# A change to a kernel

A Trainium2 kernel in Tile. Each change is traced through the code before it is run; then its result is given, and at the end why.

## The inputs

From the reference program:

~~~python
D_MODEL = 1024
BATCH = 1
SEQ = 256
DEPTH = 1
GRID_W = 64
CTX_LEN = 256
HEAD_DIM = 64
N_HEADS = 16
N_KV_HEADS = 4
GROUP = N_HEADS // N_KV_HEADS
ATTN_W = N_HEADS * HEAD_DIM
KV_W = N_KV_HEADS * HEAD_DIM
WINDOW = 128
ATTN_BLOCK = 128
ATTN_SCALE = HEAD_DIM ** -0.5
ROPE_BASE = 10000.0
ROPE_PAIRS = HEAD_DIM // 4
POOL_WINDOWS = (2, 4, 8, 16)
N_POOL_GROUPS = len(POOL_WINDOWS)
POOL_W = D_MODEL
POOL_GROUP_W = POOL_W // N_POOL_GROUPS
IN_W = ATTN_W + 2 * KV_W + POOL_W + 2 * D_MODEL
SPLIT_POINTS = (ATTN_W, ATTN_W + KV_W, ATTN_W + 2 * KV_W,
                ATTN_W + 2 * KV_W + POOL_W, ATTN_W + 2 * KV_W + POOL_W + D_MODEL)
N_EXPERTS = 32
TOP_K = 4
D_FF = D_MODEL
SWIGLU_ALPHA = 1.702
SWIGLU_LIMIT = 7.0
EXPERT_BLOCK = 128
NORM_EPS = 1e-5
NEG_INF = -1e30
EPS = 1e-6
ROPE_THETA = 10000.0
NSA_HEADS = 8
NSA_KV_GROUPS = 2
NSA_GROUP = NSA_HEADS // NSA_KV_GROUPS
NSA_WIDTH = NSA_HEADS * HEAD_DIM
KV_WIDTH = NSA_KV_GROUPS * HEAD_DIM
CMP_BLOCK = 32
def setup_inputs(seed=0):
    out = dict(first_inputs(seed))
    for name, value in second_inputs(seed + 1).items():
        if name != "x":
            out[name + "_2"] = value
    for name, value in third_inputs(seed + 2).items():
        if name != "x":
            out[name + "_3"] = value
    return out
def setup_inputs(seed=0):
    import zlib
    import numpy as np
    out = dict(_drawn_inputs(seed))
    spreads = {}
    factors = {'attn_sink': 8.0}
    for name, (base, spread) in spreads.items():
        noise = np.random.default_rng([zlib.crc32(name.encode()), seed]).standard_normal(out[name].shape)
        drawn = base * np.exp(spread * noise) if base else spread * noise
        out[name] = jnp.asarray(drawn.astype(out[name].dtype))
    for name, factor in factors.items():
        out[name] = (out[name] * factor).astype(out[name].dtype)
    return out
~~~

## The kernel

This version passes the check below. Parts that the changes do not touch are left out, as marked.

~~~python
from itertools import chain
import numpy as np
import concourse.bass as bass
from concourse import mybir
from concourse.bass import ds
F32 = mybir.dt.float32
F32R = mybir.dt.float32r
U32 = mybir.dt.uint32
I32 = mybir.dt.int32
AF = mybir.ActivationFunctionType
ALU = mybir.AluOpType
AX = mybir.AxisListType
PSUM = bass.MemoryType.PSUM
P = 128
NEG = -1e30
MOE_RING = 8
T = 256
D = 1024
class Ctx:
    pass
def bcast_rows(ap1d, n=P):
    return ap1d.unsqueeze(0).broadcast_to([n, ap1d.shape[-1]])
def in_turn(*gens, rounds=None):
    live = list(gens)
    while live and rounds != 0:
        rounds = rounds and rounds - 1
        for g in list(live):
            for _ in range(g[1]):
                if next(g[0], live) is live:
                    live.remove(g)
                    break
def step(gen, n):
    for _ in range(n):
        next(gen, None)
def body(tc, A, out, stages=("b1", "moe", "b2", "peer", "b3"), dbg=None):
    nc = tc.nc
    dbg = dbg or {}
    uid = [0]
    def nm(s):
        uid[0] += 1
        return f"{s}_{uid[0]}"
    class Pool:
        def __init__(self, name, bufs=1, nb=None, **k):
            self.nb = nb or {}
            if k.get("space") is None:
                k["reuse_waits"] = "tile"
            self.cm = tc.tile_pool(name=name, bufs=bufs, **k)
        def __enter__(self):
            self.p = self.cm.__enter__()
            return self
        def __exit__(self, *a):
            return self.cm.__exit__(*a)
        def __call__(self, tag, shape, dt=F32, bufs=None):
            bufs = self.nb.get(tag, bufs)
            kw = {} if bufs is None else {"bufs": bufs}
            return self.p.tile(list(shape), dt, tag=tag, name=nm(tag), **kw)
    mm = nc.tensor.matmul
    with Pool("cst") as cst, Pool("ring", bufs=5) as ring, Pool("psum", nb={"ps": 4, "pd": 3, "pa": 1}, space=PSUM) as psp:
        def pst():
            return psp("ps", [P, 512])
        def psd():
            return psp("pd", [P, 512])
        def psa():
            return psp("pa", [P, 512])
        K = Ctx()
        K.ring = ring
        K.flip = 0
        K.pending = None
        K.ahead = {}
        K.waiting = []
        ident = cst("ident", [P, P])
        nc.sync.dma_start(ident, A["c_ident"])
        cols = cst("cols", [P, A["p_cols"].shape[1]])
        nc.sync.dma_start(cols, A["p_cols"])
        x = cst("x", [P, 2, D])
        nc.sync.dma_start(x, A["x"].rearrange("(a p) d -> p a d", p=P))
        mhalf = cst("mhalf", [P, 4])
        nc.vector.memset(mhalf, -0.5)
        ones = cst("ones", [P, P])
        nc.vector.memset(ones, 1.0)
        mods = {}
        def col(name):
            o, n = COLS[name]
            return cols[:, o : o + n]
        def load(src):
            sh = src.shape
            n = 1
            for s in sh[1:]:
                n *= s
            v = K.ring("w", [P, 2048])[0 : sh[0], 0:n]
            if len(sh) == 3:
                v = v.rearrange("p (k n) -> p k n", k=sh[1])
            elif len(sh) == 4:
                v = v.rearrange("p (a b n) -> p a b n", a=sh[1], b=sh[2])
            nc.sync.dma_start(v, src)
            return v
        def load8(src):
            return [load(src[:, 4 * h : 4 * h + 4, :]) for h in range(2)]
        def split(pool, raw, n, eng=None):
            h = pool("wh", [P, 1024], F32R)[:, 0:n]
            l = pool("wl", [P, 1024], F32R)[:, 0:n]
            nc.scalar.copy(h, raw)
            K.flip += 1
            eng = eng or (nc.gpsimd if K.flip % 4 == 0 else nc.vector)
            eng.tensor_tensor(l, raw, h.bitcast(F32), ALU.subtract)
            return h, l
        def dense_steps(pool, hTs, halves, n=512, k0=0, kt=8):
            ps = [(psd if i < 2 else pst)() for i in range(2 * len(hTs))]
            def at(kk):
                raw = halves[kk // 4]
                raw = raw[kk % 4 // 2] if isinstance(raw, list) else raw[:, kk % 4 : kk % 4 + 2, :]
                raw = raw.rearrange("p k n -> p (k n)")
                wh, wl = split(pool, raw, 2 * n)
                for i, (hh, hl) in enumerate(hTs):
                    for a in range(2):
                        o = ps[2 * i + a][:, 0:n]
                        for m, (h, w) in enumerate(((hh, wh), (hl, wh), (hh, wl))):
                            for k in range(2):
                                ins = mm(o, h[:, kk - k0 + k, a * P : (a + 1) * P], w[:, k * n : (k + 1) * n],
                                         start=(kk == k0 and m == 0 and k == 0), stop=(kk == k0 + kt - 2 and m == 2 and k == 1))
                later(ins)
            return ps, at
        def dense(pool, hTs, halves, n=512, k0=0, kt=8):
            ps, at = dense_steps(pool, hTs, halves, n, k0, kt)
            for kk in range(k0, k0 + kt, 2):
                at(kk)
            return ps
        def dense_T(pool, hT, halves, psd=psd):
            ps = [psd(), psd()]
            hh, hl = hT
            for kk in range(0, 8, 2):
                raw = halves[kk // 4][:, kk % 4 : kk % 4 + 2, :].rearrange("p k n -> p (k n)")
                wh, wl = split(pool, raw, 1024)
                for n2 in range(2):
                    for m, (h, w) in enumerate(((hh, wh), (hl, wh), (hh, wl))):
                        for k in range(2):
                            for n in range(2):
                                c = k * 512 + (2 * n2 + n) * P
                                mm(ps[n2][:, n * T : (n + 1) * T], w[:, c : c + P], h[:, kk + k, :],
                                   start=(kk == 0 and m == 0 and k == 0 and n == 0), stop=(kk == 6 and m == 2 and k == 1), skip_group_check=True)
            return ps
        def ada_start(pool, names):
            cpad = pool("cpad", [P, 8, 32])
            nc.gpsimd.memset(cpad, 0.0)
            for j, n in enumerate(names):
                c = col(n)
                t = pool("silu", [P, 8], bufs=2)
                nc.scalar.activation(t, c, AF.Tanh, scale=0.5)
                nc.vector.tensor_scalar(t, t, 0.5, 0.5, ALU.mult, ALU.add)
                nc.vector.tensor_tensor(cpad[:, :, j], t, c, ALU.mult)
            return cpad
        def ada(pool, cpad, wdram, chunks, mod, nvec, bname, psd=psd):
            for c in chunks:
                w = load8(wdram[c])
                ps = psd()
                for j in range(2):
                    for g in range(4):
                        k = 2 * g + j
                        mm(ps[32 * g : 32 * g + 32], cpad[:, k, :], w[k // 4][:, k % 4, :], start=(j == 0), stop=(j == 1), tile_position=(0, 32 * g))
                r = pool("b2", [P, 512])
                nc.scalar.copy(r, ps)
                pt = psd()
                for b in range(4):
                    nc.tensor.transpose(pt[:, b * P : (b + 1) * P], r[:, b * P : (b + 1) * P], ident)
                pv = pt.rearrange("p (b g v) -> p b g v", b=4, g=4)
                for v in range(nvec):
                    m = lambda t: t[:, 0:16].rearrange("p (s k) -> p s k", s=2)[:, :, 2 * c : 2 * c + 2]
                    d = m(mod[:, v, :])
                    nc.vector.tensor_reduce(d, pv[:, :, :, v].rearrange("p (s k) g -> p s k g", s=2), AX.X, ALU.add)
                    nc.vector.tensor_tensor(d, d, m(col(bname)), ALU.add)
        def silu(t, name):
            c = col(name)
            nc.scalar.activation(t, c, AF.Tanh, scale=0.5)
            nc.vector.tensor_scalar(t, t, 0.5, 0.5, ALU.mult, ALU.add)
            nc.vector.tensor_tensor(t, t, c, ALU.mult)
            return t
        def later(ins=None, turns=2):
            for e in list(K.waiting):
                e[1] += 1
                if ins is None:
                    e[0]()
                elif e[1] >= turns:
                    with K.tc.issue_after(ins.ins):
                        e[0]()
                else:
                    continue
                K.waiting.remove(e)
        def ada_group(pool, sv, src, g4, mod, bname, ws=(), tag="aacc", wtag=None):
            def reduced(acc, h):
                ps = psa()
                for c in range(2):
                    mm(ps[32 * c : 32 * c + 32], ones[:, 0:32], acc[:, c * 512 : (c + 1) * 512], start=True, stop=True, tile_position=(0, 32 * c))
                r = acc[0:64, 0:512]
                nc.scalar.copy(r, ps[0:64])
                pt = psa()
                for b in range(4):
                    nc.tensor.transpose(pt[:, b * 64 : (b + 1) * 64], r[:, b * P : (b + 1) * P], ident[0:64, 0:64])
                pv = pt[:, 0:256].rearrange("p (b c v) -> p c b v", b=4, c=2)
                m = lambda t: t[:, 16 * g4 + 8 * h : 16 * g4 + 8 * h + 8].rearrange("p (c b) -> p c b", c=2)
                nc.vector.tensor_tensor(m(mod[:, 0, :]), pv[:, :, :, 0], m(col(bname)), ALU.add)
            for i in range(8):
                h, k = i // 4, 2 * (i % 4)
                if i < len(ws):
                    w = [ws[i][:, 0, :], ws[i][:, 1, :]]
                elif wtag is None:
                    w = load(src[:, k : k + 2, h * 1024 : (h + 1) * 1024])
                    w = [w[:, 0, :], w[:, 1, :]]
                else:
                    w = [pool(wtag, [P, 1024]) for _ in range(2)]
                    for j in range(2):
                        nc.sync.dma_start(w[j], src[:, k + j, h * 1024 : (h + 1) * 1024])
                    yield
                if k == 0:
                    later()
                    acc = pool(tag, [P, 1024])
                t = w[0] if k else acc
                nc.scalar.activation(t, w[0], AF.Copy, scale=sv[:, k : k + 1])
                nc.vector.scalar_tensor_tensor(t, w[1], sv[:, k + 1 : k + 2], t, ALU.mult, ALU.add)
                if k:
                    (nc.vector if k == 6 else nc.gpsimd).tensor_tensor(acc, acc, t, ALU.add)
                if k == 6:
                    K.waiting.append([lambda acc=acc, h=h: reduced(acc, h), 0])
                if wtag is None:
                    yield
        def gate_rows(pool, tag, gcol, psd=psd, g=None):
            g = pool(tag, [P, D]) if g is None else g
            for h in range(2):
                ps = psd()
                for k in range(4):
                    d = pool("diag", [P, P], bufs=2)
                    nc.vector.tensor_scalar(d, ident, gcol[:, 4 * h + k : 4 * h + k + 1], None, ALU.mult)
                    mm(ps[:, k * P : (k + 1) * P], ones, d, start=True, stop=True)
                nc.scalar.copy(g[:, h * 512 : (h + 1) * 512], ps)
            return g
        def rms_stats(pool, src, n, eps, tag="rs"):
            m = len(src)
            r = pool(tag + "_r", [P, m], bufs=2)
            for i, s in enumerate(src):
                j = pool("b4", [P, n])
                v = pool(tag + "_v", [P, 2], bufs=3)
                if i % 2 == 0:
# ... lines 242 to 247 left out
        def scaled(pool, xt, eps, tag, xs=None):
            r = rms_stats(pool, [xt[:, 0, :], xt[:, 1, :]], D, eps)
            xs = pool(tag, [P, 2, D]) if xs is None else xs
            nc.vector.tensor_scalar(xs[:, 0, :], xt[:, 0, :], r[:, 0:1], None, ALU.mult)
            nc.scalar.activation(xs[:, 1, :], xt[:, 1, :], AF.Copy, scale=r[:, 1:2])
            return r, xs
        def normed(pool, eps, tag):
# ... lines 255 to 261 left out
            for a in range(2):
                j = pool("b4", [P, D])
                nc.scalar.activation(j, x[:, a, :], AF.Square, accum_out=v[:, a : a + 1])
                nc.vector.tensor_tensor(xg[:, a, :], x[:, a, :], gb, ALU.mult)
                j = pool("b4", [P, D])
                if a:
                    nc.scalar.activation(j, xg[:, a, :], AF.Square, accum_out=v[:, 2 + a : 3 + a])
# ... lines 269 to 275 left out
            def finish():
                with K.tc.issue_after(ins.ins):
                    nc.vector.tensor_scalar(v[:, 0:2], v[:, 0:2], 1.0 / D, eps1, ALU.mult, ALU.add)
                nc.gpsimd.tensor_tensor(v[:, 0:2], v[:, 0:2], mhalf[:, 0:2], ALU.pow)
                nc.vector.tensor_scalar(x[:, 0, :], xg[:, 0, :], v[:, 0:1], None, ALU.mult)
                nc.scalar.activation(x[:, 1, :], xg[:, 1, :], AF.Copy, scale=v[:, 1:2])
            return xs, finish
        def transposed(src, ks, use):
            for k2 in ks[::2]:
                pt = pst()
                for k in (k2, k2 + 1):
                    for a in range(2):
                        nc.tensor.transpose(pt[:, (k - k2) * T + a * P : (k - k2) * T + (a + 1) * P], src[:, a, k * P : (k + 1) * P], ident)
                use(k2, pt)
        def to_T(src, dst, nk=8, scale=1.0):
            def use(k, pt):
                d = dst[:, k : k + 2, :].rearrange("p k t -> p (k t)")
                if (k // 2) % 2 == 0:
                    nc.scalar.activation(d, pt, AF.Copy, scale=scale)
                else:
                    nc.vector.tensor_scalar(d, pt, scale, None, ALU.mult)
            transposed(src, range(nk), use)
        def mod_T(src, dst, gs):
            def use(k2, pt):
                for k in (k2, k2 + 1):
                    t = pt[:, (k - k2) * T : (k - k2 + 1) * T]
                    if k % 2 == 0:
                        nc.scalar.activation(dst[:, k, :], t, AF.Copy, scale=gs[:, k : k + 1])
                    else:
                        nc.vector.tensor_scalar(dst[:, k, :], t, gs[:, k : k + 1], None, ALU.mult)
            transposed(src, range(8), use)
# ... lines 307 to 330 left out
        def gmod(pool, tag, g, sc):
            t = pool(tag, [P, 8])
            nc.vector.scalar_tensor_tensor(t, sc, 1.0, g, ALU.add, ALU.mult)
            return t
        def residual(pool, ps, gate, a, n0, n):
            t = pool("b2", [P, 512])
            nc.vector.tensor_tensor(t[:, 0:n], ps[:, 0:n], gate[:, n0 : n0 + n], ALU.mult)
            nc.vector.tensor_tensor(x[:, a, n0 : n0 + n], x[:, a, n0 : n0 + n], t[:, 0:n], ALU.add)
        def row(pool, dram, tag="row"):
            t = pool(tag, [P, D])
            nc.sync.dma_start(t, bcast_rows(dram))
            return t
        def final_norm(pool, gb, eps, dst):
            r = rms_stats(pool, [x[:, 0, :], x[:, 1, :]], D, eps)
            for a in range(2):
                nc.vector.scalar_tensor_tensor(dst[:, a, :], x[:, a, :], r[:, a : a + 1], gb, ALU.mult, ALU.mult)
# ... lines 347 to 351 left out
        def settle():
            if K.pending:
                with Pool("end") as wp:
                    final_norm(wp, *K.pending, x)
                K.pending = None
        def show(n):
            if n in dbg:
                settle()
                nc.sync.dma_start(dbg[n].rearrange("(a p) d -> p a d", p=P), x)
# ... lines 361 to 396 left out
def rope(K, pool, src, dst_ap, nh, na, cosF, sinS):
    nc = K.nc
    hw = 64 // (2 * na)
    tA = pool("b4", [P, nh * 64])
    tB = pool("b4", [P, nh * 64])
    s3 = src.rearrange("p (h d) -> p h d", h=nh)
    nc.vector.tensor_tensor(tA.rearrange("p (h d) -> p h d", h=nh), s3, cosF.unsqueeze(1).broadcast_to([P, nh, 64]), ALU.mult)
# ... lines 404 to 417 left out
def block1(K):
    nc, mm, pst, psd, A, x, ident, cst, Pool = K.nc, K.mm, K.pst, K.psd, K.A, K.x, K.ident, K.cst, K.Pool
    col, load, load8, mods = K.col, K.load, K.load8, K.mods
    nb = {"b8": 10, "b4": 5, "b2": 4, "wh": 3, "wl": 3, "aacc": 1, "aw": 2}
    with Pool("b1", nb=nb) as wp:
        mods[1] = mod = cst("mod1", [P, 2, 48])
        mods[2] = cst("mod2", [P, 1, 48])
        cpad = K.ada_start(wp, ("c", "c_ctx"))
        fill = chain(*(K.ada_group(wp, cpad[:, :, 0], A["w_ada_g"][g], g + 1, mod, "b_ada", wtag="aw") for g in range(2)),
                     K.ada_group(wp, K.silu2, A["w_ada_2"][0], 0, mods[2], "b_ada_2", wtag="aw"))
        _, xs = K.scaled(wp, x, 1e-5, "b8")
        V = wp("V", [P, 4, T])
# ... lines 430 to 458 left out
        def bias(c):
            b = wp("b2", [P, 512])
            nc.sync.dma_start(b, bcast_rows(A["b_in"][c * 512 : (c + 1) * 512]))
            return b
        krow = wp("b2", [P, 2, T])
        kdup = wp("b8", [P, 4, 512])
        KH = wp("b8", [P, 4, 512], F32R)
        KW = wp("b8", [64, 4, 512], F32R)
# ... lines 467 to 488 left out
        QT = []
# ... lines 490 to 494 left out
            def use(k, pt, qt=QT[h]):
                d = qt[:, k : k + 2, :].rearrange("p h t -> p (h t)")
                nc.scalar.activation(d, pt, AF.Copy, scale=0.125)
                nc.vector.scalar_tensor_tensor(d[64:128], pt[64:128], 0.125, d[64:128].bitcast(F32), ALU.mult, ALU.subtract)
            K.transposed(q2, range(8), use)
        OT = [wp("b8", [P, 8, T], F32R) for _ in range(2)]
        def scores(hp, a):
            step(fill, 1)
            p = wp("b4", [P, 2, 512])
            ng = wp("ng", [P, 2], bufs=3)
            es = wp("es", [P, 4], bufs=3)
# ... lines 506 to 519 left out
        for n, (hp, a) in enumerate(turns):
            (p, es), ahead = ahead, n < 15 and scores(*turns[n + 1])
            if a == 0:
                PT = [wp("b4", [P, 4, T]) for _ in range(2)]
# ... lines 524 to 547 left out
        U = wp("b8", [P, 2, D])
# ... lines 549 to 556 left out
        PL = [wp("b8", [P, 8, T], F32R) for _ in range(2)]
# ... lines 558 to 573 left out
        M = wp("b8", [P, 2, D])
        for h in range(2):
            m = [M[:, a, h * 512 : (h + 1) * 512] for a in range(2)]
            for j, (o, wn) in enumerate(((PL, "w_pool_br"), (OT, "w_attn_br"))):
# ... lines 578 to 580 left out
                G = [wp("b2", [P, 512]) for _ in range(2)]
# ... lines 582 to 601 left out
        K.later()
        g1 = K.gate_rows(wp, "b4", mod[:, 0, 16:24])
        MT = K.hl_T(wp, M, "b8", scale=0.5)
        K.base = router_base(K, wp)
# ... lines 606 to 609 left out
CAP = 64
NBIG = 4
GROUPS = [(j, j + 1) for j in [0] + list(range(2 + NBIG, 32, 2))]
for _i, _g in enumerate((1, 5, 9, 13)):
    GROUPS.insert(_g, (2 + _i,))
GROUPS_IN_TURN = [(0,), (1, 2), (3,), (4,), (5, 6), (7,), (8,), (9, 10), (11,), (12,), (13, 14), (15,), (16,), (17,)]
def router_base(K, wp):
    nc, A = K.nc, K.A
    w = wp("b2", [P, 512])[:, 0:256].rearrange("p (k n) -> p k n", k=8)
    nc.sync.dma_start(w, A["w_router"])
    br = K.cst("br", [P, 32])
    nc.sync.dma_start(br, bcast_rows(A["b_router"]))
    ps = K.pst()
    for k in range(8):
        K.mm(ps[:, 0:32], K.mods[1][:, 0, 24 + k : 25 + k].broadcast_to([P, P]), w[:, k, :], start=(k == 0), stop=(k == 7))
    nc.vector.tensor_tensor(br, ps[:, 0:32], br, ALU.add)
    return br
def moe(K):
    tc = K.tc
    nc, mm, pst, psd, A, x, ident, cst, Pool = K.nc, K.mm, K.pst, K.psd, K.A, K.x, K.ident, K.cst, K.Pool
    col, load, ones, mod = K.col, K.load, K.ones, K.mods[1]
    nb = {"b8": 1, "b4": 3, "b2": 7, "w": MOE_RING, "xd": 2, "at": 2, "po": 2, "gp": 2, "gpt": 2, "which": 2}
    with Pool("moe", nb=nb) as wp:
        turn = [0]
        early = {}
        def mload(src):
            turn[0] += 1
            if turn[0] % (5 + MOE_RING) >= MOE_RING:
                return load(src)
            v = wp("w", [P, 2048]).rearrange("p (k n) -> p k n", k=4)
            nc.sync.dma_start(v, src)
            return v
        def weights(name, c, e):
            if isinstance(e, int) and (name, c, e) in early:
                return early.pop((name, c, e))
            if isinstance(e, int):
                s = A[name][e, c]
            else:
                s = A[name][ds(e, 1), c].rearrange("o p k n -> (o p) k n")
            return [mload(s[:, 4 * h : 4 * h + 4, :]) for h in range(2)]
# ... lines 650 to 708 left out
        def onehots(js, rkp, gatep):
            po = wp("po", [P, 2, P])
            gp = wp("gp", [P, 2, P])
            n = len(js)
            for a in range(2):
                sh3 = [P, n, P // n]
                w3 = lambda t: t[:, a, :].rearrange("p (e c) -> p e c", e=n)
                b3 = lambda t: t[:, a, js[0] : js[0] + n].unsqueeze(2).broadcast_to(sh3)
                nc.vector.tensor_tensor(w3(po), iota[:, 0 : P // n].unsqueeze(1).broadcast_to(sh3), b3(rkp), ALU.is_equal)
                nc.vector.tensor_tensor(w3(gp), w3(po), b3(gatep), ALU.mult)
            return po, gp
# ... lines 720 to 733 left out
        def swiglu(psg, psl, act, n=P):
            g, s, l = [wp("b2", [P, 512])[0:n] for _ in range(3)]
            nc.vector.tensor_scalar(g, psg, 7.0, None, ALU.min)
            nc.scalar.activation(s, g, AF.Tanh, scale=0.851)
            nc.vector.tensor_scalar(l, psl, 7.0, -7.0, ALU.min, ALU.max)
            nc.vector.scalar_tensor_tensor(l, l, 1.0, g, ALU.add, ALU.mult)
            nc.vector.scalar_tensor_tensor(act, s, 1.0, l, ALU.add, ALU.mult)
        def experts(js):
            if js[0] == 0:
                return [0, 1]
            return [nc.values_load(ids[0:1, j : j + 1], engines=[mybir.EngineType.SP], min_val=0, max_val=31) for j in js]
        def group(g):
# ... lines 746 to 753 left out
            nc.scalar.copy(gpt, pt[:, 0:T])
            act = wp("b4", [P, D])
            n = P // len(js)
            which = wp("which", [P, P])
# ... lines 758 to 760 left out
            def product(ch, xt, bcol):
                ws = [weights(*ch, e) for e in es]
                ps = psd()
                for k in range(8):
                    for i in range(len(js)):
                        r = slice(i * n, (i + 1) * n)
                        mm(ps[r], xt[:, k, r], ws[i][k // 4][:, k % 4, :], start=(k == 0), stop=False, skip_group_check=True)
                mm(ps, which[0:32], bias[0:32, bcol : bcol + 512], start=False, stop=True, skip_group_check=True)
                return ps
# ... lines 770 to 835 left out
        def after(now, following):
            in_turn(*((g, 1) for g in now), rounds=4)
            for g in following:
                next(g)
            in_turn(*((g, 1) for g in now))
        sets = [[group(g) for g in t] for t in GROUPS_IN_TURN[1:]]
        next(first)
        after([first], sets[0])
        for i in range(3):
            after(sets[i], sets[i + 1])
        NI = 96
# ... lines 847 to 882 left out
        with tc.For_i(0, n_over, 1) as it:
# ... lines 884 to 894 left out
            nc.scalar.copy(gpt[0:CAP, :], pt[0:CAP, 0:T])
            act = wp("b4", [P, D])
            def one(name, c, xk, brow):
                s = A[name][ds(e, 1), c].rearrange("o p k n -> (o p) k n")
# ... lines 899 to 927 left out
def block2(K):
    nc, mm, pst, psd, A, x, ident, cst, Pool = K.nc, K.mm, K.pst, K.psd, K.A, K.x, K.ident, K.cst, K.Pool
    col, load, load8, mod = K.col, K.load, K.load8, K.mods[2]
    nb = {"b8": 5, "b4": 5, "b2": 4, "h2": 7, "wh": 2, "wl": 2}
    with Pool("b2", nb=nb) as wp:
        ahead = K.ahead.pop("ada", ())
        fill = chain(*(K.ada_group(wp, K.silu2, A["w_ada_2"][g], g, mod, "b_ada_2", ahead if g == 1 else (), tag="b8") for g in (1, 2)))
        rt = wp("rt", [P, 2, 2, 64])
        nc.sync.dma_start(rt, A["c_rope2"])
# ... lines 937 to 943 left out
        R = wp("b8", [P, 2, 14, 64])
        qr = wp("b4", [P, 2, 512])
        kd = wp("b4", [P, 2, 2, 256])
        cd = wp("b4", [P, 2, 2, 256])
        VS = wp("vs", [P, 2, 2, P])
        gl = wp("gl", [P, 2, 8, 3])
# ... lines 950 to 973 left out
        QT = wp("b4", [P, 4, T])
        PcT = wp("pct", [P, T])
        VB = wp("vb", [P, 8, 64])
        ONT, OHT = [[wp("oT", [P, 4, T], F32R, bufs=4) for _ in range(2)] for _ in range(2)]
        HQ, HF, HV, HG = [wp("hp", [P, 2, 512], bufs=4) for _ in range(4)]
        def attention():
            KB = [wp("b4", [P, 2, 512]) for _ in range(2)]
# ... lines 981 to 994 left out
            for v in range(2):
                w1 = load(A["w_c1"][v])
                X = wp("b2", [P, 2, T])
# ... lines 998 to 1001 left out
                XB = wp("b2", [P, 16, 2, 16])
# ... lines 1003 to 1028 left out
            KCB = wp("kcb", [P, 2, 32])
# ... lines 1030 to 1063 left out
            for hp in range(4):
                g = hp // 2
                po = pst()
                for a in range(2):
                    PT = wp("b4", [P, 2, 2, 2, P])
# ... lines 1069 to 1118 left out
        def recurrence():
# ... lines 1120 to 1156 left out
            S = wp("S", [P, 4, P], bufs=2)
# ... lines 1158 to 1162 left out
            for a in range(2):
# ... lines 1164 to 1195 left out
                for c in range(4):
# ... lines 1197 to 1207 left out
                    S = S2
# ... lines 1209 to 1222 left out
                d = [t[:, :, a * P : (a + 1) * P] for t in OHT]
                p3 = pt.rearrange("p (h t) -> p h t", h=4)
                nc.scalar.copy(d[0], p3)
                nc.vector.tensor_tensor(d[1], p3, d[0].bitcast(F32), ALU.subtract)
                yield
        G = {}
        def gates(h, j):
            if h == 0:
                G[j] = wp("b8", [P, 2, D])
            w = load8(A["w_in_2"][6 + 2 * j + h])
            for a, ps in enumerate(K.dense(wp, [hT], w)):
                nc.scalar.activation(G[j][:, a, h * 512 : (h + 1) * 512], ps, AF.Tanh, scale=0.5)
        for _ in attention():
            pass
        for _ in recurrence():
            pass
        for h in range(2):
            for j in range(2):
                gates(h, j)
                step(fill, 4)
        M = wp("b8", [P, 2, D])
        for h in range(2):
            w = load8(A["w_branch"][h])
            for j, o in enumerate((ONT, OHT)):
                for a, ps in enumerate(K.dense(wp, [o], w, k0=4 * j, kt=4)):
                    m = M[:, a, h * 512 : (h + 1) * 512]
                    t = wp("b2", [P, 512]) if j else m
                    nc.vector.scalar_tensor_tensor(t, G[j][:, a, h * 512 : (h + 1) * 512], 1.0, ps, ALU.add, ALU.mult)
                    if j:
                        nc.vector.tensor_tensor(m, m, t, ALU.add)
        MT = K.hl_T(wp, M, "b8", scale=0.5)
        K.later()
        g1 = K.gate_rows(wp, "b4", mod[:, 0, 16:24])
        for h in range(2):
            w = load8(A["w_out_2"][h])
            for a, ps in enumerate(K.dense(wp, [MT], w)):
                K.residual(wp, ps, g1, a, h * 512, 512)
TG = 16
JS = 64
def peer(K):
    nc, mm, pst, psd, A, x, ident, cst, Pool = K.nc, K.mm, K.pst, K.psd, K.A, K.x, K.ident, K.cst, K.Pool
    col, load, load8, mod, split = K.col, K.load, K.load8, K.mods[2], K.split
    gd = nc.dram_tensor("peer_gates", [P, 16, T // TG, 8, TG], F32).ap()
    nb = {"b16": 4, "b8": 4, "b4": 2, "b2": 6, "wh": 3, "wl": 3, "sm": 1, "aacc": 1}
    with Pool("peer", nb=nb) as wp:
        iota = wp("iota", [P, P])
        nc.sync.dma_start(iota, A["c_iota"][:, 0:P])
        gs = K.gmod(wp, "gs", col("g_ffn_2"), mod[:, 0, 32:40])
        _, xs = K.scaled(wp, x, 1e-6, "b8")
        hT = K.hl_T(wp, xs, "b8", gs=gs, sh=mod[:, 0, 24:32])
        qT = wp("b16", [P, 16, T])
        for c in range(4):
            for i, ps in enumerate(K.dense_T(wp, hT, load8(A["w_peer_q"][c]))):
                d = qT[:, 4 * c + 2 * i : 4 * c + 2 * i + 2, :].rearrange("p n t -> p (n t)")
                if i == 0:
                    nc.scalar.copy(d, ps)
                else:
                    nc.vector.tensor_copy(d, ps)
        S = wp("b16", [P, 2, 16, P])
        sk = load(A["peer_keys"])
        for a in range(2):
            for n4 in range(4):
                ps = pst()
                for n in range(4):
                    mm(ps[:, n * P : (n + 1) * P], qT[:, 4 * n4 + n, a * P : (a + 1) * P], sk[:, 4 * n4 + n, :], start=True, stop=True)
                nc.scalar.copy(S[:, a, 4 * n4 : 4 * n4 + 4, :].rearrange("p n k -> p (n k)"), ps)
        def top16(src, val, idx):
            nc.vector.max(val[:, 0:8], src)
            nc.vector.max_index(idx[:, 0:8], val[:, 0:8], src)
            nc.vector.match_replace(src, val[:, 0:8], src, -3e38)
            nc.vector.max(val[:, 8:16], src)
            nc.vector.max_index(idx[:, 8:16], val[:, 8:16], src)
        SLT = wp("slt", [P, 3, T])
        sh = [P, 4, 16, 16]
        def selection():
            for a in range(2):
                val = wp("sm", [P, 16, 16])
                idx = wp("smu", [P, 16, 16], U32)
                idf = wp("smf", [P, 16, 16])
                tv = wp("tv", [P, 8, 16])
                tp = wp("tp", [P, 8, 16], U32)
                kf = [wp("kf", [P, 8, 16], bufs=2) for _ in range(2)]
                sel = wp("sel", [P, 3, P])
                v4 = val.rearrange("p (h s) k -> p h s k", s=2)
                i4 = idf.rearrange("p (h s) k -> p h s k", s=2)
                for h4 in range(0, 8, 4):
                    r = slice(h4, h4 + 4)
                    for n in range(2 * h4, 2 * h4 + 8):
                        top16(S[:, a, n, :], val[:, n, :], idx[:, n, :])
                        if n % 4 == 3:
                            yield
                    C = wp("b4", [P, 4, 16, 16])
                    nc.vector.tensor_tensor(C, v4[:, r, 0, :].unsqueeze(3).broadcast_to(sh), v4[:, r, 1, :].unsqueeze(2).broadcast_to(sh), ALU.add)
                    for h in range(h4, h4 + 4):
                        top16(C[:, h - h4].rearrange("p a b -> p (a b)"), tv[:, h, :], tp[:, h, :])
                    yield
                nc.scalar.copy(idf, idx)
                pk = [wp("pk", [P, 8, 16], U32, bufs=2) for _ in range(2)]
                nc.vector.tensor_scalar(pk[0], tp, 4, None, ALU.logical_shift_right)
                nc.vector.tensor_scalar(pk[1], tp, 15, None, ALU.bitwise_and)
                for v in range(2):
                    nc.vector.tensor_copy(kf[v], pk[v])
                    for h4 in range(0, 8, 4):
                        r = slice(h4, h4 + 4)
                        C = wp("b4", [P, 4, 16, 16])
                        nc.vector.tensor_tensor(C, kf[v][:, r, :].unsqueeze(3).broadcast_to(sh), iota[:, 0:16].unsqueeze(1).unsqueeze(1).broadcast_to(sh), ALU.is_equal)
                        nc.vector.tensor_tensor(C, C, i4[:, r, v, :].unsqueeze(2).broadcast_to(sh), ALU.mult)
                        nc.vector.tensor_reduce(sel[:, v, 16 * h4 : 16 * h4 + 64].rearrange("p (h k) -> p h k", h=4), C, AX.X, ALU.add)
                    yield
                g = sel[:, 2, :].rearrange("p (h k) -> p h k", h=8)
                nc.vector.tensor_tensor(g, tv, tv[:, :, 0:1].broadcast_to([P, 8, 16]), ALU.subtract)
                nc.scalar.activation(g, g, AF.Exp)
                z = wp("z", [P, 8])
                nc.vector.tensor_reduce(z, g, AX.X, ALU.add)
                nc.vector.reciprocal(z, z)
                nc.vector.tensor_tensor(g, g, z.unsqueeze(2).broadcast_to([P, 8, 16]), ALU.mult)
                pt = psd()
                for v in range(3):
                    nc.tensor.transpose(pt[:, v * P : (v + 1) * P], sel[:, v, :], ident)
                nc.vector.tensor_copy(SLT[:, :, a * P : (a + 1) * P], pt[:, 0 : 3 * P].rearrange("p (v t) -> p v t", v=3))
                for tg in range(a * P // TG, (a + 1) * P // TG):
                    st = wp("b8", [P, P, TG])
                    for q in range(TG // 4):
                        t0 = tg * TG + q * 4
                        o1, o2 = [wp("b2", [P, 4, P]) for _ in range(2)]
                        for v, o in enumerate((o1, o2)):
                            nc.vector.tensor_tensor(o, iota.unsqueeze(1).broadcast_to([P, 4, P]), SLT[:, v, t0 : t0 + 4].unsqueeze(2).broadcast_to([P, 4, P]), ALU.is_equal)
                        ps = psd()
                        for i in range(4):
                            nc.scalar.activation(o1[:, i, :], o1[:, i, :], AF.Copy, scale=SLT[:, 2, t0 + i : t0 + i + 1])
                            mm(ps[:, i * P : (i + 1) * P], o1[:, i, :], o2[:, i, :], start=True, stop=True)
                        nc.scalar.copy(st[:, :, 4 * q : 4 * q + 4].rearrange("p j t -> p t j"), ps.rearrange("p (t j) -> p t j", t=4))
                    nc.sync.dma_start(gd[:, :, tg, :, :].rearrange("p b j t -> p b (j t)"), st.rearrange("p (b j) t -> p b (j t)", b=16))
                    yield
        hh, hl = hT
        def up(j, dst, eng):
            u = load(A["peer_u"][j // 4][:, j % 4 : j % 4 + 2, :])
            ps = pst()
            for i in range(2):
                wh, wl = split(wp, u[:, i, :], 1024, eng)
                o = ps[:, i * T : (i + 1) * T]
                for k in range(8):
                    c = slice(k * P, (k + 1) * P)
                    mm(o, wh[:, c], hh[:, k, :], start=(k == 0), stop=False)
                    mm(o, wh[:, c], hl[:, k, :], start=False, stop=False)
                for k in range(8):
                    mm(o, wl[:, k * P : (k + 1) * P], hh[:, k, :], start=False, stop=(k == 7))
            nc.scalar.activation(dst, ps, AF.Gelu_apprx_tanh)
        gt = {}
        def down(j, a2, first, last):
            v = load(A["peer_v"][j // 4][:, j % 4 : j % 4 + 2, :])
            if j % 8 == 0:
                gt[0] = wp("b8", [P, T // TG, 8, TG])
                nc.sync.dma_start(gt[0].rearrange("p g j t -> p (g j t)"), gd[:, j // 8].rearrange("p g j t -> p (g j t)"))
            w = a2.rearrange("p (j t) -> p j t", j=2)
            gj = gt[0][:, :, j % 8 : j % 8 + 2, :].rearrange("p g j t -> p j g t")
            nc.vector.tensor_tensor(w.rearrange("p j (g t) -> p j g t", t=TG), w.rearrange("p j (g t) -> p j g t", t=TG), gj, ALU.mult)
            h = wp("b2", [P, 2, T], F32R)
            l = wp("b2", [P, 2, T], F32R)
            nc.scalar.copy(h, w)
            nc.vector.tensor_tensor(l, w, h.bitcast(F32), ALU.subtract)
            for i in range(2):
                vh, vl = split(wp, v[:, i, :], 1024, nc.vector)
                f, s = first and i == 0, last and i == 1
                parts = ((h, vh), (l, vh), (h, vl))
                for n, (p, q) in enumerate(parts):
                    for a in range(2):
                        for c in range(2):
                            ins = mm(acc[2 * a + c], p[:, i, a * P : (a + 1) * P], q[:, c * 512 : (c + 1) * 512], start=(f and n == 0), stop=(s and n == 2))
            K.later(ins, 1)
        K.mods[3] = cst("mod3", [P, 1, 48])
        sv = K.silu(K.silu2, "c_3")
        fill = chain(*(K.ada_group(wp, sv, A["w_ada_3"][g], g, K.mods[3], "b_ada_3") for g in range(3)))
        held = []
        def first_columns():
            for j in range(0, JS, 2):
                if j % 16 == 0:
                    held.append(wp("b16", [P, 16 * T]))
                up(j, held[-1][:, (j % 16) * T : (j % 16 + 2) * T], nc.gpsimd)
                yield
        in_turn((selection(), 1), (first_columns(), 1))
        acc = [psd(), psd(), psd(), pst()]
        for j in range(JS, P, 2):
            a2 = wp("b2", [P, 2 * T])
            up(j, a2, nc.vector)
            if j > JS:
                down(j - 2, prev, j == JS + 2, False)
            prev = a2
            step(fill, 1)
        K.later()
        down(P - 2, prev, False, False)
        g2 = K.gate_rows(wp, "b4", mod[:, 0, 40:48], pst)
        K.pending = (load(bcast_rows(A["g_final_2"])), 1e-6)
        for j in range(0, JS, 2):
            down(j, held[j // 16][:, (j % 16) * T : (j % 16 + 2) * T], False, j == JS - 2)
        for a in range(2):
            for c in range(2):
                K.residual(wp, acc[2 * a + c], g2, a, c * 512, 512)
def block3(K):
    nc, mm, pst, psd, A, x, ident, cst, Pool = K.nc, K.mm, K.pst, K.psd, K.A, K.x, K.ident, K.cst, K.Pool
    col, load, load8, mod = K.col, K.load, K.load8, K.mods[3]
    nb = {"b8": 4, "b4": 6, "b2": 7, "f2": 10, "wh": 4, "wl": 4}
    with Pool("b3", nb=nb) as wp:
        dist = wp("dist", [P, 2, T])
        nc.sync.dma_start(dist, A["c_dist"])
        gs = K.gmod(wp, "gs", col("g_mix_3"), mod[:, 0, 8:16])
        xs, finish = K.normed(wp, 1e-6, "b8")
        hT = K.hl_T(wp, xs, "b8", gs=gs, sh=mod[:, 0, 0:8])
        finish()
        def proj_T(c):
            return [p.rearrange("p (n t) -> p n t", n=2) for p in K.dense_T(wp, hT, load8(A["w_in_3"][c]))]
        QT = wp("b4", [P, 4, T])
        KB = wp("b8", [P, 4, 2, T])
        nc.gpsimd.memset(KB, 0.0)
        V = wp("b4", [P, 2, 512])
        for i, ps in enumerate(proj_T(1)):
            nc.scalar.copy(KB[0:64, 2 * i : 2 * i + 2, 0, :], ps[0:64])
            nc.vector.tensor_copy(KB[64:128, 2 * i : 2 * i + 2, 1, :], ps[64:128])
        for i, ps in enumerate(proj_T(0)):
            nc.scalar.activation(QT[:, 2 * i : 2 * i + 2, :], ps, AF.Copy, scale=0.125)
        for a, ps in enumerate(K.dense(wp, [hT], load8(A["w_in_3"][2]))):
            nc.scalar.copy(V[:, a, :], ps)
        orow = wp("b4", [P, 2, 512])
        for hp in range(4):
            po = pst()
            for a in range(2):
                nk = P * (a + 1)
                ps = pst()
                mm(ps[:, 0 : 2 * nk].rearrange("p (i k) -> p i k", i=2), QT[:, hp, a * P : (a + 1) * P], KB[:, hp, :, 0:nk], start=True, stop=True)
                s = wp("b2", [P, 2, T])
                m = wp("m2", [P, 2], bufs=3)
                z = wp("z2", [P, 2], bufs=3)
                for i in range(2):
                    nc.vector.scalar_tensor_tensor(s[:, i, 0:nk], dist[:, a, 0:nk], 2.0 ** -(2 * hp + i + 1), ps[:, i * nk : (i + 1) * nk], ALU.mult, ALU.add)
                nc.vector.tensor_reduce(m, s[:, :, 0:nk], AX.X, ALU.max)
                nc.vector.tensor_scalar(m, m, -1.0, None, ALU.mult)
                for i in range(2):
                    nc.scalar.activation(s[:, i, 0:nk], s[:, i, 0:nk], AF.Exp, bias=m[:, i : i + 1], accum_out=z[:, i : i + 1])
                nc.vector.reciprocal(z, z)
                pT = wp("b2", [P, 2, 2, P])
                pt = pst()
                for i in range(2):
                    for k in range(a + 1):
                        nc.tensor.transpose(pt[:, (i * (a + 1) + k) * P : (i * (a + 1) + k + 1) * P], s[:, i, k * P : (k + 1) * P], ident)
                nc.scalar.copy(pT[:, :, 0 : a + 1, :], pt[:, 0 : 2 * nk].rearrange("p (i k q) -> p i k q", i=2, k=a + 1))
                for i in range(2):
                    h = 2 * hp + i
                    for k in range(a + 1):
                        mm(po[:, a * P + i * 64 : a * P + i * 64 + 64], pT[:, i, k, :], V[:, k, h * 64 : h * 64 + 64], start=(k == 0), stop=(k == a))
                nc.vector.tensor_tensor(orow[:, a, 2 * hp * 64 : (2 * hp + 2) * 64].rearrange("p (i d) -> p i d", i=2), po[:, a * P : (a + 1) * P].rearrange("p (i d) -> p i d", i=2),
                                        z.unsqueeze(2).broadcast_to([P, 2, 64]), ALU.mult)
        ra = K.rms_stats(wp, [orow[:, 0, :], orow[:, 1, :]], 512, 1e-6, tag="ra")
        for a in range(2):
            nc.vector.tensor_scalar(orow[:, a, :], orow[:, a, :], ra[:, a : a + 1], None, ALU.mult)
        zc = wp("zc", [P, 4])
        nc.vector.memset(zc, 0.0)
        OT = K.hl_T(wp, orow, "b4", nk=4, gs=col("g_attn_out_3"), sh=zc)
        cw, cb = col("conv_w_3"), col("conv_b_3")
        UT = wp("ut", [P, 4, T])
        CT = wp("ct", [P, 4, T + 2])
        VT = wp("vt", [P, 4, T])
        VH = [wp("vh", [P, 4, T], F32R, bufs=2) for _ in range(2)]
        nc.vector.memset(CT[:, :, 0:2], 0.0)
        for i, ps in enumerate(proj_T(3)):
            nc.scalar.copy(UT[:, 2 * i : 2 * i + 2, :], ps)
        for i, ps in enumerate(proj_T(4)):
            nc.vector.tensor_tensor(CT[:, 2 * i : 2 * i + 2, 2 : T + 2], UT[:, 2 * i : 2 * i + 2, :], ps, ALU.mult)
        for c in range(4):
            y = VT[:, c, :]
            nc.scalar.activation(y, CT[:, c, 0:T], AF.Identity, bias=cb[:, c : c + 1], scale=cw[:, c : c + 1])
            nc.vector.scalar_tensor_tensor(y, CT[:, c, 1 : T + 1], cw[:, 4 + c : 5 + c], y, ALU.mult, ALU.add)
            nc.vector.scalar_tensor_tensor(y, CT[:, c, 2 : T + 2], cw[:, 8 + c : 9 + c], y, ALU.mult, ALU.add)
        for i, ps in enumerate(proj_T(5)):
            v = VT[:, 2 * i : 2 * i + 2, :]
            nc.vector.tensor_tensor(v, v, ps, ALU.mult)
        sq = UT
        nc.scalar.activation(sq, VT, AF.Square)
        pss = psd()
        for a in range(2):
            for c in range(4):
                mm(pss[:, a : a + 1], sq[:, c, a * P : (a + 1) * P], K.ones[:, 0:1], start=(c == 0), stop=(c == 3))
        rc = wp("rc", [P, 2])
        nc.vector.tensor_scalar(rc, pss[:, 0:2], 1.0 / 512, 1e-6, ALU.mult, ALU.add)
        nc.gpsimd.tensor_tensor(rc, rc, K.mhalf[:, 0:2], ALU.pow)
        for c in range(4):
            g = col("g_conv_out_3")[:, c : c + 1]
            nc.scalar.activation(VH[0][:, c, :], VT[:, c, :], AF.Copy, scale=g)
            nc.vector.scalar_tensor_tensor(VH[1][:, c, :], VT[:, c, :], g, VH[0][:, c, :].bitcast(F32), ALU.mult, ALU.subtract)
        g1 = K.gate_rows(wp, "gr", mod[:, 0, 16:24])
        for h in range(2):
            w = load8(A["w_out_3"][h])
            tv = []
            for a, ps in enumerate(K.dense(wp, [VH], w, k0=4, kt=4)):
                t = wp("f2", [P, 512])
                nc.scalar.activation(t, ps, AF.Copy, scale=rc[:, a : a + 1])
                tv.append(t)
            for a, ps in enumerate(K.dense(wp, [OT], w, k0=0, kt=4)):
                nc.vector.tensor_tensor(tv[a], tv[a], ps, ALU.add)
                K.residual(wp, tv[a], g1, a, h * 512, 512)
        gs2 = K.gmod(wp, "gs2", col("g_ffn_3"), mod[:, 0, 32:40])
        _, xs = K.scaled(wp, x, 1e-6, "b8")
        fT = K.hl_T(wp, xs, "b8", gs=gs2, sh=mod[:, 0, 24:32])
        g2 = K.gate_rows(wp, "gr", mod[:, 0, 40:48])
        fw, fb = col("ffn_conv_w_3"), col("ffn_conv_b_3")
        gf = K.row(wp, A["g_final_3"])
        acc = [psd(), psd(), psd(), pst()]
        def conv(ps, c):
            y = wp("f2", [P, 2, T])
            for i in range(2):
                s = ps[:, i * T : (i + 1) * T]
                nc.scalar.activation(y[:, i, :], s, AF.Identity, bias=fb[:, c + i : c + i + 1], scale=fw[:, 88 + c + i : 89 + c + i])
                nc.vector.scalar_tensor_tensor(y[:, i, 1:T], s[:, 0 : T - 1], fw[:, 44 + c + i : 45 + c + i], y[:, i, 1:T], ALU.mult, ALU.add)
                nc.vector.scalar_tensor_tensor(y[:, i, 2:T], s[:, 0 : T - 2], fw[:, c + i : c + i + 1], y[:, i, 2:T], ALU.mult, ALU.add)
            return y
        def up(f):
            pv, pg = K.dense_T(wp, fT, load8(A["w_up_3"][f]), pst)
            yv = conv(pv, 2 * f)
            yg = conv(pg, 22 + 2 * f)
            t = wp("f2", [P, 2, T])
            nc.scalar.activation(t, yg, AF.Tanh, scale=0.5)
            nc.vector.scalar_tensor_tensor(t, t, 1.0, yg, ALU.add, ALU.mult)
            nc.vector.scalar_tensor_tensor(t, t, 0.5, yv, ALU.mult, ALU.mult)
            h = wp("f2", [P, 2, T], F32R)
            l = wp("f2", [P, 2, T], F32R)
            nc.scalar.copy(h, t)
            nc.vector.tensor_tensor(l, t, h.bitcast(F32), ALU.subtract)
            return h, l
        def down(f, hl):
            wd = load(A["w_down_3"][f])
            for i in range(2):
                wh, wl = K.split(wp, wd[:, i, :], 1024)
                for n, (p, q) in enumerate(((hl[0], wh), (hl[1], wh), (hl[0], wl))):
                    for a in range(2):
                        for c in range(2):
                            mm(acc[2 * a + c], p[:, i, a * P : (a + 1) * P], q[:, c * 512 : (c + 1) * 512],
                               start=(f == 0 and i == 0 and n == 0), stop=(f == 10 and i == 1 and n == 2))
# ... lines 1559 to 1569 left out
def _chunk(w, n=512):
    k, m = w.shape
    return np.ascontiguousarray(w.reshape(k // P, P, m // n, n).transpose(2, 1, 0, 3))
def _cols(v):
    return np.ascontiguousarray(v.reshape(-1, P).T)
_COL_NAMES = ["c", "c_ctx", "c_2", "c_3", "b_ada", "b_ada_2", "b_ada_3", "norm1_g", "norm2_g", "g_mix_2", "g_ffn_2",
              "g_mix_3", "g_ffn_3", "pool_scale", "conv_w_3", "conv_b_3", "g_attn_out_3", "g_conv_out_3", "ffn_conv_w_3",
              "ffn_conv_b_3"]
_COL_N = {"c": 8, "c_ctx": 8, "c_2": 8, "c_3": 8, "b_ada": 48, "b_ada_2": 48, "b_ada_3": 48, "norm1_g": 8, "norm2_g": 8,
          "g_mix_2": 8, "g_ffn_2": 8, "g_mix_3": 8, "g_ffn_3": 8, "pool_scale": 8, "conv_w_3": 12, "conv_b_3": 4,
          "g_attn_out_3": 4, "g_conv_out_3": 4, "ffn_conv_w_3": 132, "ffn_conv_b_3": 44}
COLS = {}
# ... lines 1582 to 1585 left out
def _rope_tab(ang, na):
    c, s = np.cos(ang.astype(np.float64)), np.sin(ang.astype(np.float64))
    cf = np.stack([c, c], axis=2).reshape(T, 64)
    sf = np.stack([-s, s], axis=2).reshape(T, 64)
    t = np.stack([cf, sf], axis=1).astype(np.float32)
    return np.ascontiguousarray(t.reshape(2, P, 2, 64).transpose(1, 0, 2, 3))
def constants():
    f = np.float32
    C = {}
# ... lines 1595 to 1628 left out
    same = (s[:, None] // 32) == (s[None, :] // 32)
# ... lines 1630 to 1635 left out
def layout(I):
    f = lambda n: np.asarray(I[n])
    A = {}
# ... lines 1639 to 1695 left out
def kernel(**inputs):
    import concourse.bacc as _bacc
    import concourse.tile as _tile
    from concourse.bass_utils import run_bass_kernel_spmd as _run
    nc = _bacc.Bacc("TRN2", target_bir_lowering=False, num_devices=1)
    arrays, aps = {}, {}
    for name, a in layout(inputs).items():
        a = np.ascontiguousarray(a)
        arrays[f"in_{name}"] = a
        aps[name] = nc.dram_tensor(f"in_{name}", a.shape, mybir.dt.from_np(a.dtype), kind="ExternalInput").ap()
    out = nc.dram_tensor("out_0_dram", (T, D), F32, kind="ExternalOutput").ap()
# ... lines 1707 to 1711 left out
~~~

## The check

Each version is built for the chip and then run in the instruction-level simulator with its race detector on. The run must end, and the outputs must be finite and agree with the reference within bounds. A version can fail by a data race, a semaphore race, a deadlock, NaN or inf, wrong values, a read of memory that it has not written, or a refusal by the build. The simulator fills memory that was never written with NaN and refuses most reads of bytes that still belong to an earlier tile. Tile gives a tile its slot at its first write; tiles of one tag take their slots in the order in which the code first writes them, while other ready work may be reordered; a deadlock over slots is found when the kernel is built.

## Change 1, to the kernel above

~~~diff
--- before.py
+++ after.py
@@ -1,4 +1,4 @@
-from itertools import chain
+from itertools import chain, cycle
 import numpy as np
 import concourse.bass as bass
 from concourse import mybir
@@ -96,9 +96,8 @@
             return v
         def load8(src):
             return [load(src[:, 4 * h : 4 * h + 4, :]) for h in range(2)]
-        def split(pool, raw, n, eng=None):
-            h = pool("wh", [P, 1024], F32R)[:, 0:n]
-            l = pool("wl", [P, 1024], F32R)[:, 0:n]
+        def split(pool, raw, n, eng=None, tags=("wh", "wl")):
+            h, l = [pool(t, [P, 1024], F32R)[:, 0:n] for t in tags]
             nc.scalar.copy(h, raw)
             K.flip += 1
             eng = eng or (nc.gpsimd if K.flip % 4 == 0 else nc.vector)
@@ -1355,11 +1354,12 @@
                     nc.sync.dma_start(gd[:, :, tg, :, :].rearrange("p b j t -> p b (j t)"), st.rearrange("p (b j) t -> p b (j t)", b=16))
                     yield
         hh, hl = hT
+        spare = cycle([("wh", "wl")])
         def up(j, dst, eng):
             u = load(A["peer_u"][j // 4][:, j % 4 : j % 4 + 2, :])
             ps = pst()
             for i in range(2):
-                wh, wl = split(wp, u[:, i, :], 1024, eng)
+                wh, wl = split(wp, u[:, i, :], 1024, eng, next(spare))
                 o = ps[:, i * T : (i + 1) * T]
                 for k in range(8):
                     c = slice(k * P, (k + 1) * P)
@@ -1382,7 +1382,7 @@
             nc.scalar.copy(h, w)
             nc.vector.tensor_tensor(l, w, h.bitcast(F32), ALU.subtract)
             for i in range(2):
-                vh, vl = split(wp, v[:, i, :], 1024, nc.vector)
+                vh, vl = split(wp, v[:, i, :], 1024, nc.vector, next(spare))
                 f, s = first and i == 0, last and i == 1
                 parts = ((h, vh), (l, vh), (h, vl))
                 for n, (p, q) in enumerate(parts):
@@ -1402,6 +1402,7 @@
                 yield
         in_turn((selection(), 1), (first_columns(), 1))
         acc = [psd(), psd(), psd(), pst()]
+        spare = cycle([("wh", "wl")] * 3 + [("b4", "b4")])
         for j in range(JS, P, 2):
             a2 = wp("b2", [P, 2 * T])
             up(j, a2, nc.vector)
@@ -1411,6 +1412,7 @@
             step(fill, 1)
         K.later()
         down(P - 2, prev, False, False)
+        spare = cycle([("wh", "wl")])
         g2 = K.gate_rows(wp, "b4", mod[:, 0, 40:48], pst)
         K.pending = (load(bcast_rows(A["g_final_2"])), 1e-6)
         for j in range(0, JS, 2):
~~~

### Trace

1. The hunks, in order.
- Import: `cycle` joins `chain`.
- `split`: gains `tags=("wh", "wl")`; h and l become two `[P, 1024]` F32R tiles, one per tag, sliced to `0:n`.
- `peer`, before `up`: `spare = cycle([("wh", "wl")])`.
- `up` and `down`: pass `next(spare)` as tags.
- After `in_turn(...)`: `spare = cycle([("wh", "wl")] * 3 + [("b4", "b4")])`.
- After `down(P - 2, ...)`: `spare` returns to wh/wl only. Pool tags touched: wh (3), wl (3), b4 (2) of pool "peer". No PSUM or semaphore text changes.

2. Name binding. `spare` is a local of `peer`, read by the closures `up` and `down`, rebound in `peer` itself. A closure reads the cell at call time, so each rebinding is seen. `first_columns` calls `up` during `in_turn`, before the second binding, so its pairs are all wh/wl. The first `up` runs after `spare` is first assigned, since the generators are only advanced in `in_turn`.

3. Other callers of `split`. `dense_steps` and `dense_T` call `split(pool, raw, 2 * n)` and `split(pool, raw, 1024)`; block3 calls `K.split(wp, wd[:, i, :], 1024)`. Default tags give h from wh and then l from wl, as before. `peer` unpacks `K.split`. The tile creation order and the `nc.scalar.copy(h, raw)` first write are unchanged.

4. Tile name. `Pool.__call__` uses `tag=tag, name=nm(tag)`, and `nm` appends a fresh uid, so two b4 tiles in one list have distinct names.

5. Size of b4. Tiles of one tag share slots sized to the largest. The b4 tiles in peer: `C = wp("b4", [P, 4, 16, 16])` is 1024 F32 = 4096 bytes; `gate_rows(wp, "b4", ...)` is `[P, D]` = 4096 bytes; `rms_stats` takes `pool("b4", [P, n])` with n = 1024, 4096 bytes. The new tile is `[P, 1024]` F32R, 4 bytes each, 4096 bytes. The slot size does not grow, so SBUF space is unchanged. A tag mixing F32 and F32R already occurs: in peer, `wp("b2", [P, 2, T], F32R)` beside `wp("b2", [P, 4, P])`.

6. Count of b4 slots. `nb` gives `"b4": 2`. The pair needs exactly two live at once: h and l. Question: can any other b4 tile be live in the loop, so that the pair waits for a slot that never frees? In the loop the users would be `selection` (ended with `in_turn`, which runs until both generators are removed), `ada_group`, and `hl_T`. `ada_group` with `fill` here uses `tag="aacc"` and `wtag` None, hence `load` from the ring and acc from aacc; its products go to psa. So no b4 there. `hl_T` is called with "b8" before; its body is left out, but its call is over, and its returned hT was given tag "b8". The `C` tiles end in `selection`.

7. Loop by hand. Trip j = 64: `up` takes pairs 0 and 1 (wh/wl, wh/wl). No `down`, as j > JS is false. Trip j = 66: `up` takes pairs 2 (wh/wl) and 3 (b4/b4); `down(64)` takes 0 and 1. Trip j = 68: `up` takes 2, 3; `down(66)` takes 0, 1. So from 66 on, each trip has one b4 pair, always on `up`'s i = 1. Trip j = 126: the same. The tail `down(126)` takes two wh/wl pairs. The counts: 2 + 31·4 + 2 = 128, with 31 b4 pairs.

8. First b4 pair, trip 66, in `up`. h's first write is `nc.scalar.copy(h, raw)`; l's is `eng.tensor_tensor(l, raw, h.bitcast(F32), ALU.subtract)` with eng = `nc.vector`. Both slots were last held by `C` tiles of `selection` a = 1, v = 1: read last by the VectorE `tensor_reduce`. Tile adds the wait for the release. Does anything that must release those tiles depend on the new write? `selection`'s C tiles precede in code and rest on nothing later. Closed.

9. Next b4 pair, trip 68. h must wait for the previous h's readers: the subtract, and the matmuls `mm(o, wh[:, c], hh[:, k, :])` and `hl`. l must wait for `mm(o, wl[:, ...], hh[:, k, :])`. Those belong to `up(66)`, all earlier in code, on PSUM from `pst()`. Could `up(66)`'s matmuls wait for something after `up(68)`? They need hT and the `pst` bank. ps has 4 slots, of which `acc[3]` holds one throughout; the three others rotate and each is freed by `nc.scalar.activation(dst, ps, AF.Gelu_apprx_tanh)` of its own `up`. `dst` is a2 of b2, taken in order. Tiles of one tag are first written in code order, so h before l in b4: h 66, l 66, h 68, l 68. h 68 takes the slot h 66 had, or l 66's. No cycle: l's writer needs only h, raw and a slot freed by older work.

10. Does pairing within one tag deadlock against order? h and l share b4, with two slots; l 66 needs one slot while h 66 holds the other. The holder of the second is a finished `C`, or an older pair. Two suffice. With wh/wl the depth was 3 each; here the b4 pair is single-buffered, costing only time.

11. After the loop: `K.later()` runs any waiting `reduced`, which uses psa and acc only. Then `gate_rows(wp, "b4", ..., pst)` makes `g = pool("b4", [P, D])`, written by `nc.scalar.copy`, held to the final residuals. From here that g occupies one of two b4 slots. Question: does any split still ask for b4 after that? `spare = cycle([("wh", "wl")])` is set immediately before `gate_rows`, and the held-column `down` calls use only wh/wl. Closed by that line; had it been absent, h would take the other slot and l would never get one.

12. `K.later(ins, 1)` at the end of `down` puts `reduced` behind the last matmul of `down` on its engine. In trip j the order in code is `up(j)`, `down(j - 2)`, `step(fill, 1)`; the b4 pair is written in `up(j)` before `down`. `reduced` reads acc (aacc) and needs psa; nothing there waits on b4.

13. Operand legality. The matmul takes `wh[:, c]` F32R stationary with hh F32R moving, as before. The writes go to SBUF by ScalarE copy and VectorE subtract from SBUF. In `down` vh and vl are only ever wh/wl by the phase of step 7. `raw` is the ring tile's slice `u[:, i, :]` of 1024, equal to n, so `[:, 0:n]` covers the whole tile; every byte read later is written first. Both VectorE inputs start at partition 0, one quadrant.

14. Reads of stale tiles: is a b4 tile read after a newer one takes its slot? wh and wl are read only inside `up`'s own i iteration. g is read in `K.residual` at the end, and no b4 tile is requested after it in peer's printed lines. `K.pending` takes the ring through `load`, and `settle` uses its own pool "end".

15. Weighing. Values are unchanged: the same splits and the same sums, in other slots. Buffer order within wh and wl only gets fewer requests. The riskiest access is the b4 pair next to `gate_rows`' long-held g with only two slots; the reset of `spare` before `gate_rows` closes it, together with the finished `selection` for the start. The left-out `hl_T` and `rms_stats` lines could hold b4 only before the loop, with two slots that `selection` already cycled. No fault found; the forecast is a pass.

Verdict before the run: it passes the check (chance of passing: 93 in 100).

### Result

The version passed the check.

## Why change 1 passed

A near version deadlocked:

~~~text
DeadlockException: Deadlock detected!
Tile b4_3122_16940 (needed by I-16942, InstTensorTensor from kernel.py::104) is waiting for a slot of tag 'b4' of pool 'peer' (bufs=2); all of that tag's slots are held by b4_3096_16844, b4_3121_16939.
Tile wh_3141_17042 (needed by I-17044, InstTensorCopy from kernel.py::101) is waiting for a slot of tag 'wh' of pool 'peer' (bufs=3); all of that tag's slots are held by wh_3126_16962, wh_3128_16978, wh_3133_17001.
Tile w_3152_17113 (needed by I-17114, InstDMACopy from kernel.py::95) is waiting for a slot of tag 'w' of pool 'ring' (bufs=5); all of that tag's slots are held by w_3107_16873, w_3116_16916, w_3130_16994, w_3137_17033, w_3145_17074.
[cut]
~~~

From that version to this one:

~~~diff
--- before.py
+++ after.py
@@ -1355,10 +1355,10 @@
                     yield
         hh, hl = hT
-        spare = cycle([("wh", "wl")] * 3 + [("b4", "b4")])
+        spare = cycle([("wh", "wl")])
         def up(j, dst, eng):
             u = load(A["peer_u"][j // 4][:, j % 4 : j % 4 + 2, :])
             ps = pst()
             for i in range(2):
-                wh, wl = split(wp, u[:, i, :], 1024, eng, next(spare) if j >= JS else ("wh", "wl"))
+                wh, wl = split(wp, u[:, i, :], 1024, eng, next(spare))
                 o = ps[:, i * T : (i + 1) * T]
                 for k in range(8):
@@ -1403,4 +1403,5 @@
         in_turn((selection(), 1), (first_columns(), 1))
         acc = [psd(), psd(), psd(), pst()]
+        spare = cycle([("wh", "wl")] * 3 + [("b4", "b4")])
         for j in range(JS, P, 2):
             a2 = wp("b2", [P, 2 * T])
@@ -1412,4 +1413,5 @@
         K.later()
         down(P - 2, prev, False, False)
+        spare = cycle([("wh", "wl")])
         g2 = K.gate_rows(wp, "b4", mod[:, 0, 40:48], pst)
         K.pending = (load(bcast_rows(A["g_final_2"])), 1e-6)
~~~

Tag b4 of pool "peer" has two slots, and a split on `("b4", "b4")` needs both, one for h and one for l. `g2 = K.gate_rows(wp, "b4", ...)` takes one slot until `K.residual` reads it after every `down`. The pass rests on `spare = cycle([("wh", "wl")])` standing just before that call.

In the near version the four-pair cycle runs on. The loop takes 2 + 31 × 4 = 126 pairs and the tail `down` two more, so the held column j = 0 gets entries 0 and 1, and j = 2 gets 2 and 3. Entry 3 is b4/b4, for its second split.

The names fit: g is b4_3096_16844, the eight `diag` and two `pst` tiles carry the numbers to 3106, and the next load is w_3107_16873. The load of `down(2)` is w_3116_16916; its h is b4_3121_16939, and l, b4_3122_16940, finds no slot. The instruction is `InstTensorTensor`, the subtract.

The l tile waits for g's release, g for the residuals, and they for acc, which needs the matmuls reading l. The wh and ring waits likely follow from it. The rule comes from the code's slot counts and the message. In the passing version the loop and tail pairs all precede g in code, and their readers do not need g.

On a chip. No chip run of this version is shown, and a pass in the simulator leaves that open.

The trace in hindsight. The forecast was right. Step 11 decided it: it names g's long hold and predicts that without the reset "l would never get one", which the near version's message shows.

Step 7 is false: "The tail `down(126)` takes two wh/wl pairs". The loop uses 126 pairs, and 126 mod 4 = 2, so the tail takes entries 2 and 3, the second b4/b4. Its "31 b4 pairs" should be 32 (128 / 4).

Step 13 repeats it: "In `down` vh and vl are only ever wh/wl"; the tail's last pair is b4. Step 14 shares the slip: it looks for readers of a b4 pair only in `up`, and the tail's b4 pair is read in `down`.

That pair comes before `gate_rows`, so it frees without g, and the pass settles that it builds. Steps 6 and 15 rested on left-out `hl_T` lines.

To carry over. When temporaries borrow slots from another tag, list every long-held tile of that tag and count the rotation index through the loop tail to see which requests come after such a tile is first written.
